# A change to a kernel

A Trainium2 kernel in Tile. Each change is traced through the code before it is run; then its result is given, and at the end why.

## The inputs

From the reference program:

~~~python
D_MODEL = 1024
BATCH = 1
SEQ = 512
DEPTH = 1
DEC_BATCH = 8
DEC_SEQ = 4
PAST_LEN = 1024
PAGE_SIZE = 128
MIX_WIDTH = D_MODEL
HEAD_DIM = 64
RWKV_WIDTH = MIX_WIDTH // 2
RWKV_HEADS = RWKV_WIDTH // HEAD_DIM
ATTN_WIDTH = MIX_WIDTH - RWKV_WIDTH
ATTN_HEADS = ATTN_WIDTH // HEAD_DIM
KV_HEADS = 2
GROUP = ATTN_HEADS // KV_HEADS
DECAY_LORA = 64
AAA_LORA = 64
GATE_LORA = 128
N_RW_COLS = 3 * RWKV_WIDTH + DECAY_LORA + AAA_LORA + GATE_LORA
N_IN_COLS = N_RW_COLS + ATTN_WIDTH + 2 * KV_HEADS * HEAD_DIM
LNX_EPS = 64e-5
WINDOW = 128
ATT_BLOCK = 128
ATTN_SCALE = HEAD_DIM ** -0.5
ROPE_THETA = 500000.0
ROT_DIM = HEAD_DIM // 4
N_META = 16
N_KEYS = 128
N_EXPERTS = N_KEYS * N_KEYS
PEER_HEADS = 8
PEER_TOPK = 16
D_KEY = 256
D_HALF = D_KEY // 2
PEER_BLOCK = 256
NORM_EPS = 1e-5
NEG_INF = -1e30
F32 = jnp.float32
kernel_name = 'hymba_rwkv7_swa_sink_peer_step'
~~~

The reference program's inputs, by name, type and shape:

~~~text
x_prompt: float32 [1, 512, 1024]
x_sample: float32 [8, 4, 1024]
cache_k_win: float32 [1, 8, 128, 2, 64]
cache_v_win: float32 [1, 8, 128, 2, 64]
state_wkv: float32 [1, 8, 8, 64, 64]
state_shift: float32 [1, 8, 1024]
meta_tokens: float32 [16, 1024]
norm1_g: float32 [1, 1024]
w_in: float32 [1, 1024, 2560]
mu_shift: float32 [1, 1792]
w0: float32 [1, 512]
w_lora_w2: float32 [1, 64, 512]
a0: float32 [1, 512]
w_lora_a2: float32 [1, 64, 512]
w_lora_g2: float32 [1, 128, 512]
k_k: float32 [1, 512]
k_a: float32 [1, 512]
r_k: float32 [1, 8, 64]
lnx_w: float32 [1, 512]
lnx_b: float32 [1, 512]
attn_sinks: float32 [1, 8]
w_out: float32 [1, 1024, 1024]
norm2_g: float32 [1, 1024]
w_query: float32 [1, 1024, 2048]
sub_keys: float32 [1, 2, 128, 128]
expert_u: float32 [1, 16384, 1024]
expert_v: float32 [1, 16384, 1024]
final_norm_g: float32 [1024]
~~~

## The kernel

This version passes the check below. Parts that the changes do not touch are left out, as marked.

~~~python
from contextlib import ExitStack
import itertools
import numpy as np
import concourse.bass as bass
import concourse.tile as tile
from concourse import mybir
from concourse._compat import with_exitstack
F32 = mybir.dt.float32
I32 = mybir.dt.int32
U32 = mybir.dt.uint32
AF = mybir.ActivationFunctionType
OP = mybir.AluOpType
AX = mybir.AxisListType
PSUM = bass.MemoryType.PSUM
D = 1024
NM = 16
W = 128
NB = 8
NS = 4
HD = 64
NEG = -1e30
DECAY = float(np.exp(-0.5))
SP = 57
NT = 4
GAT = 6
NC = 568
NA = 256
LAG = 2
WST = 3
UV = 5
AHEAD = 280
RATE_G = 0.8
RATE_D = 2.4
RATE_H = 1.6
LATE = 2
GA = 6
_EARLY = set("m14 pa bt kt AR RW Bn Kn Vn g dx".split())
EARLY = 14
XB = 4
HB = 4
CONSTS = 5
ORD = [12, 13, 4, 5, 6, 7, 0, 1, 2, 3, 8, 9, 10, 11, 14, 15, 16, 17, 18, 19]
BF16 = mybir.dt.bfloat16
F32R = mybir.dt.float32r
def _constants():
# ... lines 46 to 55 left out
    q = np.arange(128)[:, None]
    kk = np.arange(256)[None, :]
    m1 = np.where((q + 128 - kk >= 0) & (q + 128 - kk < W), 0.0, NEG)
    k0 = np.arange(144)[None, :]
    m0 = np.where((q + 16 - k0 >= 0) & (q + 16 - k0 < W), 0.0, NEG)
# ... lines 61 to 65 left out
    ms = np.tile(ms, (4, 1))
# ... lines 67 to 74 left out
    iota16 = np.tile(np.arange(16), (128, 1))
    first = np.tile([0, 16, 32, 40, 48, 52, 56, 60] + list(range(64, 72)), (128, 1))
    hb = (np.arange(128) // 64)
    rks = np.zeros((128, 4, 8))
    for blk in range(4):
        rks[np.arange(128), blk, 2 * blk + hb] = 1.0
    bones = (hb[:, None] == hb[None, :]).astype(np.float32)
    parts = dict(lev=lev, ak=ak, spm=spm, sel=sel, m1=m1, rope=rope, iota16=iota16, first=first,
                 rks=rks, bones=bones, ms=ms, m0=m0, ident=np.eye(128), iota=np.tile(np.arange(128), (128, 1)))
    off, cols = {}, []
    n = 0
    for k, v in parts.items():
        v = np.asarray(v, np.float32)
        off[k] = (n, v.shape[1:])
        cols.append(v.reshape(128, -1))
        n += cols[-1].shape[1]
    return np.ascontiguousarray(np.concatenate(cols, 1)), off
_CONST, _OFF = _constants()
_MSO = _OFF["ms"][0]
def bc(ap, shape):
    return ap.to_broadcast(shape)
@with_exitstack
def hymba_step(ctx, tc, x_prompt, x_sample, cache_k, cache_v, state_wkv, state_shift, meta, norm1_g, w_in, mu, w0,
               w2, a0, a2, g2, k_k, k_a, r_k, lnx_w, lnx_b, sinks, w_out, norm2_g, w_query, sub_keys, eu, ev,
               fin_g, const, y_p, y_s, kw_p, vw_p, wkv_p, sh_p, kw_s, vw_s, wkv_s, sh_s):
    nc = tc.nc
    A, G, T, DM = nc.scalar, nc.gpsimd, nc.tensor, nc.sync
    marks = []
    class V:
        def __getattr__(self, name):
            def op(*args, **kw):
                r = getattr(nc.vector, name)(*args, **kw)
                marks.append(r.ins)
                return r
            return op
    V = V()
    uid = [0]
    def _t(pool, tag, bufs, shape, dt=F32):
        uid[0] += 1
        return pool.tile(list(shape), dt, tag=tag, name=f"{tag}_{uid[0]}", bufs=bufs)
    dr = ctx.enter_context(tc.tile_pool(name="dr", bufs=1, space=bass.MemoryType.DRAM))
    mscr = dr.tile([20, 128, NC], F32, name="mscr")
    hscr = dr.tile([NT, 128, D], F32, name="hscr")
    xscr = dr.tile([NT, 128, D], F32, name="xscr")
    hscr_s = dr.tile([32, D], F32, name="hscr_s")
    xscr_s = dr.tile([32, D], F32, name="xscr_s")
    sscr = dr.tile([32, 16, 128], F32, name="sscr")
    lscr = dr.tile([4, 128, 4, 128], F32, name="lscr")
    yscr = dr.tile([128, 8, 128], F32, name="yscr")
    gscr = dr.tile([16, 128, 128, 8], F32, name="gscr")
    gscr2 = dr.tile([128, 4, 128, 8], F32, name="gscr2")
    p0 = ctx.enter_context(tc.tile_pool(name="p0", bufs=1))
    fr = ctx.enter_context(ExitStack())
    cp = fr.enter_context(tc.tile_pool(name="cp", bufs=1))
    def small(n, kind, dt=F32):
        return _t(p0, "s" + kind, 4 if kind in "ABR" else 9 if kind == "C" else 7, [128, 8], dt)[:, 0:n]
    def gat(shape=(128, D)):
        return _t(p0, "gat", GAT, shape)
    def px2():
        return _t(p0, "x2", 1, [128, D])
    def ph2():
        return _t(p0, "h2", 1, [128, D])
    ident = p0.tile([128, 128], F32, name="ident")
    DM.dma_start(ident, const[:, _OFF["ident"][0]:_OFF["ident"][0] + 128])
    cst = cp.tile([128, _MSO], F32, name="cst")
    def C(name):
        o, shp = _OFF[name]
        n = int(np.prod(shp))
        a = cst[:, o:o + n]
        if len(shp) == 2:
            a = a.rearrange("p (a b) -> p a b", b=shp[1])
        elif len(shp) == 3:
            a = a.rearrange("p (a b c) -> p a b c", b=shp[1], c=shp[2])
        return a
    def transpose(out, in_):
        k = in_.shape[0]
        if in_.shape[1] == 128 and len(in_.shape) == 2:
            T.transpose(out, in_, ident[:k, :k])
        else:
            T.matmul(out, in_, ident[:k, :k], start=True, stop=True)
    few = p0.tile([128, 4], F32, name="few")
    epsn, epsg, half3, one = (few[:, i:i + 1] for i in range(4))
    for t, x in ((epsn, 1e-5), (epsg, 64e-5), (half3, 1.5), (one, 1.0)):
        V.memset(t, x)
    def rms(x, out, rows, g, kind="D", junk=None):
        ss, v, y, a = (small(1, kind)[:rows] for _ in range(4))
        A.activation(out if junk is None else junk, x, AF.Square, accum_out=ss)
        A.activation(y, ss, AF.Sqrt, scale=1.0 / D, bias=epsn[:rows])
        A.activation(v, ss, AF.Identity, scale=1.0 / D, bias=epsn[:rows])
        V.reciprocal(y, y)
        A.activation(a, y, AF.Square)
        A.mul(a, a, v)
        A.activation(a, a, AF.Identity, scale=-0.5, bias=half3[:rows])
        A.mul(y, y, a)
        V.scalar_tensor_tensor(out, x, y, g[:rows], OP.mult, OP.mult)
    hB = [[_t(p0, *(("gat", GAT) if 2 * g + x < GAT else ("x2", 1)), [128, 3, NC + 2 - NA], F32R) for x in range(2)]
          for g in range(3)]
    def project(blk, wt, ws, p, h, n, own, o, c0):
        DM.dma_start(wt, w_in[0][:, blk * 128:(blk + 1) * 128].rearrange("(k p) c -> p k c", p=128))
        wH, wL = ws
        A.copy(wH, wt)
        V.tensor_tensor(wL, wt, wH.bitcast(F32), OP.subtract)
        for k in range(8):
            H, L = h(k)
            for w, x in ((wH, H), (wH, L), (wL, H)):
                T.matmul(p[:, 0:n], w[:, k, :], x, start=(k == 0 and x is H and w is wH), stop=(k == 7 and w is wL))
        if blk < 14:
            A.mul(own[:, 0:n - 1], p[:, 1:n], om_c[:, blk:blk + 1])
            V.scalar_tensor_tensor(o[:, 0:n - 1], p[:, 0:n - 1], mu_c[:, blk:blk + 1], own[:, 0:n - 1], OP.mult, OP.add)
        else:
            A.copy(o[:, 0:n - 1], p[:, 1:n])
        DM.dma_start(mscr[blk][:, c0:c0 + n - 1], o[:, 0:n - 1])
    bones = C("bones")
    iota16, first = p0.tile([128, 16], F32, name="iota16"), p0.tile([128, 16], F32, name="first")
    for t, c in ((iota16, "iota16"), (first, "first")):
        DM.dma_start(t, const[:, _OFF[c][0]:_OFF[c][0] + 16])
    er = fr.enter_context(tc.tile_pool(name="er", bufs=1, side="right"))
    pe = fr.enter_context(tc.tile_pool(name="pe", bufs=1, space=PSUM, side="right"))
    def st(tag, bufs, shape, dt=F32):
        return _t(er if tag in _EARLY else sb, tag, bufs, shape, dt)
    def ax(shape):
        return st("ax", 3, shape)
    def dx(shape):
        return st("dx", 3, shape)
    side, due = [], [0.0]
    def beside(n):
        due[0] += n
        while side and due[0] >= 1.0:
            due[0] -= 1.0
            if next(side[0], None) is None:
                side.pop(0)
        due[0] = min(due[0], 1.0)
    def pA():
        return _t(pe, "pA", 1, [128, 512])
    def pB():
        return _t(pp, "pB", 2, [128, 512])
    def pC():
        return _t(pp, "pC", 2, [128, 512])
    def pD():
        return _t(pp, "pD", 2, [128, 512])
    def pQ():
        return _t(pe, "pQ", 1, [128, 512])
    def h_transposed(h, rows, put, ps):
        for half in range(2):
            p = ps().rearrange("p (a b) -> p a b", a=4)
            for j in range(4):
                k = 4 * half + j
                transpose(p[:, j, 0:rows], h[:rows, k * 128:(k + 1) * 128])
            put(half, p)
    Sst = cp.tile([128, 4, 64], F32, name="Sst")
    Sbd = cp.tile([128, 4, 2, 64], F32, name="Sbd")
    V.memset(Sbd, 0.0)
    def rwkv_prep(c0, n, more=None):
        special, meta_ = n == 40, n == 16
        e = n + 1
        room = [dx([128, D]) for _ in range(3)] if meta_ else None
        scratch = [st("gn", 2, [128, 512]) for _ in range(2)] if meta_ else None
        used = [0]
        pP = pQ if meta_ else pA
        m = room[2][:, 768:992].rearrange("p (a b) -> p a b", b=16) if meta_ else st("m14", 1, [128, 14, 128])[:, :, 0:n]
        for k0, k1 in ((12, 14), (0, 12)) if more else ((0, 14),):
            DM.dma_start(m[:, k0:k1], mscr[k0:k1, :, c0:c0 + n].rearrange("k p c -> p k c"))
        def pat():
            if not meta_:
                return st("pa", 6, [128, 4, 129])
            used[0] += 68
            return scratch[0][:, used[0] - 68:used[0]].rearrange("p (a b) -> p a b", b=17)
        def pa(n_=n):
            return pat()[:, :, 0:n_]
        th = m[0:64, 12, :]
        A.activation(th, th, AF.Tanh)
        if not meta_:
            gT = m[:, 13, :]
            A.activation(gT, gT, AF.Sigmoid)
        pw = pP().rearrange("p (a b) -> p a b", a=4)
        pz = (more or pP)().rearrange("p (a b) -> p a b", a=4)
        for b in range(4):
            T.matmul(pw[:, b, 0:n], lora[0:64, b * 128:(b + 1) * 128], th, start=True, stop=True)
            T.matmul(pz[:, b, 0:n], lora[64:128, b * 128:(b + 1) * 128], m[64:128, 12, :], start=True, stop=True)
        sgt = pat()
        sg = sgt.rearrange("p a b -> p (a b)")[:, 0:4 * e].rearrange("p (a b) -> p a b", a=4)
        G.memset(sg[:, :, 0:1], 0.0)
        a = pa()
        for b in range(4):
            A.activation(sg[:, b, 1:e], pw[:, b, 0:n], AF.Sigmoid, bias=w0_c[:, b:b + 1])
            A.activation(a[:, b, :], pz[:, b, 0:n], AF.Sigmoid, bias=a0_c[:, b:b + 1])
        if special:
            V.memset(sg[:, :, 5:41:5], 0.0)
        cst_ = pat()
        cs = cst_.rearrange("p a b -> p (a b)")[:, 0:4 * e].rearrange("p (a b) -> p a b", a=4)
        for b in range(4):
            V.tensor_tensor_scan(cs[:, b, :], d0s[:, 0:e] if special else bc(one, [128, e]), sg[:, b, :], 0.0, OP.mult, OP.add)
        E1 = pa(e)
        E2 = cs
        if n == 128:
            mid = small(4, "A")
            V.tensor_copy(mid, cs[:, :, 64])
            V.tensor_tensor(cs, cs, bc(mid.unsqueeze(2), [128, 4, e]), OP.subtract)
        A.activation(E1, cs, AF.Exp, scale=-DECAY)
        A.activation(E2, cs, AF.Exp, scale=DECAY)
        xr, xk, xv = m[:, 0:4, :], m[:, 4:8, :], m[:, 8:12, :]
        def bch(c):
            return bc(c.unsqueeze(2), [128, 4, n])
        kk = pa()
        G.tensor_tensor(kk, xk, bch(kk_c), OP.mult)
        sqt = pat()
        sq = sqt.rearrange("p a b -> p (a b)")[:, 0:4 * n].rearrange("p (a b) -> p a b", a=4)
        G.tensor_tensor(sq, kk, kk, OP.mult)
        pss = pP()
        T.matmul(pss[:, 0:4 * n], bones, sq.rearrange("p a b -> p (a b)"), start=True, stop=True)
        A.activation(sq.rearrange("p a b -> p (a b)"), pss[:, 0:4 * n], AF.Sqrt)
        V.tensor_scalar(sq, sq, 1e-12, None, OP.max)
        V.reciprocal(sq, sq)
        V.tensor_tensor(kk, kk, sq, OP.mult)
        if meta_:
            bt, kt = (room[2][:, o:o + 64].rearrange("p (a b) -> p a b", b=n) for o in (512, 576))
            AR = room[2][:, 640:768].rearrange("p (a c b) -> p a c b", a=4, c=2)
        else:
            bt = st("bt", 1, [128, 4, 128])[:, :, 0:n]
            kt = st("kt", 1, [128, 4, 128])[:, :, 0:n]
            if special:
                own = ax([128, D])
                AR = own[:, 672:992].rearrange("p (a c b) -> p a c b", a=4, c=2)
            else:
                AR = st("AR", 1, [128, 4, 2, 128])
        V.scalar_tensor_tensor(kt, a, -1.0, bch(ka_c), OP.add, OP.mult)
        V.scalar_tensor_tensor(kt, kt, 1.0, xk, OP.add, OP.mult)
        if not meta_:
            rk = pa()
            G.tensor_tensor(rk, xr, kt, OP.mult)
        G.tensor_tensor(bt, kk, a, OP.mult)
        V.tensor_tensor(AR[:, :, 0, :], kk, E1[:, :, 0:n], OP.mult)
        G.tensor_tensor(AR[:, :, 1, :], xr, E1[:, :, 1:e], OP.mult)
        V.tensor_tensor(bt, bt, E2[:, :, 1:e], OP.mult)
        V.tensor_tensor(kt, kt, E2[:, :, 1:e], OP.mult)
        bon = gn = None
        if not meta_:
            pbn = pP()
            for b in range(4):
                T.matmul(pbn[:n, 0:8], rk[:, b, :], rksel[:, b, :], start=(b == 0), stop=(b == 3))
            bon = small(8, "B")
            V.tensor_copy(bon[:n], pbn[:n, 0:8])
        if special:
            RW = st("h2T", 1, [128, 2, 8, 64])
            Bn, Kn, Vn, gn = (st(x, 2 if x == "sco0" else 1, [128, 512]) for x in ("sco0", "sco0", "ce", "sco1"))
        elif meta_:
            RW = room[0].rearrange("p (c h d) -> p c h d", c=2, h=8)
            Bn, Kn, Vn = room[1][:, 0:512], room[1][:, 512:1024], room[2][:, 0:512]
        else:
            RW = st("RW", 1, [128, 2, 8, 64])
            Bn, Kn, Vn, gn = (st(x, 1, [128, 512]) for x in ("Bn", "Kn", "Vn", "g"))
        for src, dst in ((AR[:, :, 0, :], None), (bt, Bn), (kt, Kn), (xv, Vn)):
            p = pP()
            for b in range(4):
                transpose(p[:n, b * 128:(b + 1) * 128], src[:, b, :])
            if dst is None:
                A.mul(RW[:n, 1], p[:n].rearrange("p (h d) -> p h d", h=8), -1.0)
            else:
                A.copy(dst[:n], p[:n])
        if not meta_:
            p = pP()
            T.matmul(p[:n, :], gT, g2s, start=True, stop=True)
            A.copy(gn[:n], p[:n])
        if special:
            ends = st("endS", 1, [128, 4, 8])
            V.tensor_copy(ends, E1[:, :, 4:40:5])
        else:
            ends = small(8, "A").rearrange("p (a b) -> p a b", b=2)
            V.tensor_copy(ends[:, :, 0:1], E1[:, :, n:e])
            V.tensor_copy(ends[:, :, 1:2], E2[:, :, 0:1])
        return dict(n=n, own=scratch[1] if meta_ else own if special else None, AR=AR, bt=bt, kt=kt, RW=RW, Bn=Bn, Kn=Kn, Vn=Vn, bon=bon, g=gn, ends=ends)
    def wkv_local(r):
        n, AR, bt, kt, RW = r["n"], r["AR"], r["bt"], r["kt"], r["RW"]
        Bn, Kn, Vn = r["Bn"], r["Kn"], r["Vn"]
        special, meta_ = n == 40, n == 16
        pL = pC if meta_ else pB
        count = {}
        def lt(tag, bufs, *shape):
            if not meta_:
                return st(tag, bufs, [128, *shape, 128])[..., 0:n]
            count[tag] = count.get(tag, -1) + 1
            o = 64 * (dict(LT=0, XT=2, XP=4, AK=6)[tag] + count[tag] % bufs)
            x = r["own"][:, o:o + 64]
            return x.rearrange("p (a b) -> p a b", b=n) if len(shape) == 1 else x.rearrange("p (a c b) -> p a c b", c=2, b=n)
        lev = C("lev")
        m_ak = C("spm")[:n] if special else C("ak")[:n, :, 0:n]
        if special:
            ys = ax([128, D])
            Yl = ys[:, 0:512].rearrange("p (a b) -> p a b", b=64)
        elif not meta_:
            Yl = st("Yl", 1, [128, 8, 64])
        LT, RB, X = [], [], []
        for hg in range(2):
            LTa = lt("LT", 2, 4)
            if special:
                RBT = ys[:, 512 + 160 * hg:672 + 160 * hg].rearrange("p (a b) -> p a b", b=n)
            elif not meta_:
                RBT = st("RB", 2, [128, 4, 128])
            for hb in range(2):
                pb = 64 * hb
                AK = lt("AK", 1, 2, 2)
                pb_ = pL()[:, 0:4 * n].rearrange("p (a b c) -> p a b c", a=2, b=2)
                pk_ = pL()[:, 0:4 * n].rearrange("p (a b c) -> p a b c", a=2, b=2)
                for bl in range(2):
                    blk = 2 * hg + bl
                    rhs = AR[pb:pb + 64, blk]
                    T.matmul(pb_[:n, bl].rearrange("p a n -> p (a n)"), bt[pb:pb + 64, blk, :], rhs, start=True, stop=True)
                    T.matmul(pk_[:n, bl].rearrange("p a n -> p (a n)"), kt[pb:pb + 64, blk, :], rhs, start=True, stop=True)
                V.tensor_tensor(LTa[:n, hb:4:2, :], pb_[:n, :, 0, :], bc(m_ak[:, 0:1, :], [n, 2, n]), OP.mult)
                if not meta_:
                    V.tensor_tensor(RBT[:n, hb:4:2, :], pb_[:n, :, 1, :], bc(m_ak[:, 1:2, :], [n, 2, n]), OP.mult)
                V.tensor_tensor(AK[:n], pk_[:n], bc(m_ak.unsqueeze(1), [n, 2, 2, n]), OP.mult)
                pr = pL()[:, 0:256].rearrange("p (a b c) -> p a b c", a=2, b=2)
                for c in range(1 if meta_ else 2):
                    for bl in range(2):
                        h = 4 * hg + 2 * bl + hb
                        T.matmul(pr[:n, c, bl, :], AK[:n, bl, c, :], Vn[:n, 64 * h:64 * h + 64], start=True, stop=True)
                hs = slice(4 * hg + hb, 4 * hg + hb + 3, 2)
                A.copy(RW[:n, 0, hs, :], pr[:n, 0])
                if not meta_:
                    A.copy(Yl[:n, hs, :], pr[:n, 1])
            LT.append(LTa)
            if not meta_:
                RB.append(RBT)
        def part(x, k, c):
            if n % 2 ** (k + 1):
                return x.unsqueeze(2)
            return x.rearrange("p q (b c w) -> p q b c w", c=2, w=2 ** k)[:, :, :, c, :]
        def put_level(k, hg, src):
            if k == 5 and n == 128:
                for g in range(2):
                    A.copy(X[hg][64 * g:64 * g + 32, :, 64 * g + 32:64 * g + 64], src[64 * g:64 * g + 32, :, g, :])
                return
            o = part(X[hg][:n], k, 1)
            V.copy_predicated(o, bc(part(lev[:n, k:k + 1, 0:n].bitcast(U32), k, 1), list(o.shape)), src)
        def some(k):
            m = n if n % 2 ** (k + 1) else n // 2
            w = n if m == n else 2 ** k
            return pL()[:n, 0:4 * m].rearrange("p (q b w) -> p q b w", q=4, w=w)
        def q4():
            return pL()[:, 0:4 * n].rearrange("p (a b) -> p a b", a=4)
        for hg in range(2):
            XT = lt("XT", 2, 4)
            A.copy(XT[:n], bc(ident[:n, 0:n].unsqueeze(1), [n, 4, n]))
            X.append(XT)
            put_level(0, hg, part(LT[hg][:n], 0, 1))
        for k in range(1, 4 if meta_ else 6):
            xs = []
            for hg in range(2):
                pX = q4()
                for q in range(4):
                    transpose(pX[:n, q, :], X[hg][:n, q, :])
                XP = lt("XP", 2, 4)
                A.copy(XP[:n], pX[:n])
                xs.append(XP)
            for hg in range(2):
                pP, o = some(k), part(xs[hg][:n], k, 0)
                for q in range(4):
                    T.matmul(pP[:, q], LT[hg][:n, q, :], o[:, q], start=True, stop=True)
                A.copy(o, pP)
            for hg in range(2):
                pQ, x = some(k), part(X[hg][:n], k, 1)
                for q in range(4):
                    T.matmul(pQ[:, q], xs[hg][:n, q, :], x[:, q], start=True, stop=True)
                put_level(k, hg, pQ)
        if n == 128:
            xs = []
            for hg in range(2):
                pX = q4()
                for q in range(4):
                    transpose(pX[:, q, :], X[hg][:, q, :])
                XP = st("XP", 2, [128, 4, 128])
                A.copy(XP[0:64, :, 0:64], pX[0:64, :, 0:64])
                xs.append(XP)
            for hg in range(2):
                pP = pL()
                for q in range(4):
                    T.matmul(pP[64:128, 64 * q:64 * q + 64], LT[hg][0:64, q, 64:128], xs[hg][0:64, q, 0:64], start=True,
                             stop=True)
                A.copy(xs[hg][64:128, :, 0:64], pP[64:128, 0:256].rearrange("p (a b) -> p a b", a=4))
            for hg in range(2):
                pQ = pL()
                for q in range(4):
                    T.matmul(pQ[0:64, 64 * q:64 * q + 64], xs[hg][64:128, q, 0:64], X[hg][64:128, q, 64:128], start=True,
                             stop=True)
                A.copy(X[hg][0:64, :, 64:128], pQ[0:64, 0:256].rearrange("p (a b) -> p a b", a=4))
        if meta_:
            for hg in range(2):
                pW = pL()[:, 0:256].rearrange("p (a b) -> p a b", a=4)
                for q in range(4):
                    T.matmul(pW[:n, q, :], X[hg][:n, q, :], RW[:n, 0, 4 * hg + q, :], start=True, stop=True)
                A.copy(RW[:n, 0, 4 * hg:4 * hg + 4, :], pW[:n])
            return None
        out = dict(Yl=Yl, RB=RB)
        if special:
            sx = r["own"]
            W2T = sx[:, 512:512 + 4 * n].rearrange("p (a b) -> p a b", a=4)
            for hg in range(2):
                pW = pL()[:, 0:2 * n].rearrange("p (a b) -> p a b", a=2)
                for q in range(4):
                    pb = 64 * (q % 2)
                    T.matmul(pW[pb:pb + 64, q // 2, :], RW[:n, 1, 4 * hg + q, :], X[hg][:n, q, :], start=True, stop=True)
                A.copy(W2T[:, 2 * hg:2 * hg + 2, :], pW)
            out.update(W2T=W2T, U=sx[:, 0:512])
        for hg in range(2):
            pW = pL().rearrange("p (a b) -> p a b", a=4)
            for q in range(4):
                T.matmul(pW[:n, q, :], X[hg][:n, q, :], RW[:n, :, 4 * hg + q, :], start=True, stop=True)
            A.copy(RW[:n, :, 4 * hg:4 * hg + 4, :], pW[:n].rearrange("p a (c d) -> p c a d", c=2))
        if special:
            return out
        R2T = st("R2T", 1, [128, 4, 128])
        for hg in range(2):
            pR = pL()[:, 0:256].rearrange("p (a b) -> p a b", a=2)
# ... lines 489 to 493 left out
        for blk in range(4):
            for hb in range(2):
                h = 2 * blk + hb
                hc = slice(64 * h, 64 * h + 64)
                o = pS[64 * hb:64 * hb + 64, 64 * blk:64 * blk + 64]
                T.matmul(o, Kn[:, hc], Vn[:, hc], start=True, stop=False)
                T.matmul(o, Bn[:, hc], RW[:, 0, h, :], start=False, stop=True)
        Sl = st("Sl", 1, [128, 4, 64])
        A.copy(Sl, pS[:, 0:256].rearrange("p (a b) -> p a b", a=4))
        M = st("M", 1, [128, 4, 128])
        pM = pL().rearrange("p (a b) -> p a b", a=4)
        for blk in range(4):
            T.matmul(pM[:, blk, :], RW[:, 1, 2 * blk:2 * blk + 2, :].rearrange("p a b -> p (a b)"), Bn[:, 128 * blk:128 * blk + 128], start=True,
                     stop=True)
        V.tensor_tensor(M, pM, bc(bones.unsqueeze(1), [128, 4, 128]), OP.mult)
        G.tensor_tensor(M, M, bc(ident.unsqueeze(1), [128, 4, 128]), OP.add)
        for hg in range(2):
            pY = pL()[:, 0:256].rearrange("p (a b) -> p a b", a=4)
# ... lines 512 to 517 left out
    def gn_out(r, y, ycat):
# ... lines 519 to 523 left out
        V.tensor_scalar(mn, su, 1.0 / HD, None, OP.mult)
        V.tensor_tensor(y3, y3, bc(mn.unsqueeze(2), [n, 8, 64]), OP.subtract)
        sq = st("gn", 2, [128, 8, 64])[:n]
        A.activation(sq, y3, AF.Square)
        vs = small(8, "C")[:n]
        V.tensor_reduce(vs, sq, AX.X, OP.add)
        rs, a = small(8, "C")[:n], small(8, "C")[:n]
        A.activation(rs, vs, AF.Sqrt, scale=1.0 / HD, bias=epsg[:n])
        V.tensor_scalar(vs, vs, 1.0 / HD, epsg[:n], OP.mult, OP.add)
        V.reciprocal(rs, rs)
        V.tensor_tensor(a, rs, rs, OP.mult)
        V.scalar_tensor_tensor(a, a, -0.5, vs, OP.mult, OP.mult)
        V.scalar_tensor_tensor(rs, a, 1.5, rs, OP.add, OP.mult)
        V.tensor_tensor(y3, y3, bc(rs.unsqueeze(2), [n, 8, 64]), OP.mult)
        yf = y[:n]
        G.tensor_tensor(yf, yf, lnw[:n], OP.mult)
        G.tensor_tensor(yf, yf, lnb[:n], OP.add)
        G.tensor_tensor(sq, r["Vn"][:n].rearrange("p (h d) -> p h d", h=8), bc(r["bon"][:n].unsqueeze(2), [n, 8, 64]),
                        OP.mult)
        V.tensor_tensor(y3, y3, sq, OP.add)
        V.tensor_tensor(ycat[:n, 0:512], yf, r["g"][:n], OP.mult)
    def wkv_chain(r, l, ycat):
        ends = r["ends"]
        S0 = st("S0", 1, [128, 4, 64])
        V.tensor_tensor(S0, Sst, bc(ends[:, :, 1:2], [128, 4, 64]), OP.mult)
        for hb in range(2):
            pb = 64 * hb
            A.copy(Sbd[pb:pb + 64, :, hb, :], S0[pb:pb + 64])
        pC_ = pC()[:, 0:256].rearrange("p (a b) -> p a b", a=4)
        for blk in range(4):
# ... lines 554 to 560 left out
        Y = st("gn", 2, [128, 512])
        V.tensor_tensor(Y, pY, l["Yl"].rearrange("p a b -> p (a b)"), OP.add)
        gn_out(r, Y, ycat)
    def meta_state(r):
        n = r["n"]
        pm = pC()
        for blk in range(4):
            for hb in range(2):
                h = 2 * blk + hb
                hc = slice(64 * h, 64 * h + 64)
                o = pm[64 * hb:64 * hb + 64, 64 * blk:64 * blk + 64]
                T.matmul(o, r["Bn"][:n, hc], r["RW"][:n, 0, h, :], start=True, stop=False)
                T.matmul(o, r["Kn"][:n, hc], r["Vn"][:n, hc], start=False, stop=True)
        V.tensor_tensor(Sst, pm[:, 0:256].rearrange("p (a b) -> p a b", a=4), bc(r["ends"][:, :, 0:1], [128, 4, 64]),
                        OP.mult)
    def sample_s0():
        s0 = [dx((128, 2, 512)) for _ in range(2)]
        s0T = [s0[b // 2][:, b % 2, :] for b in range(4)]
        for b in range(NB):
            s0i = st("gn", 2, [64, 512])
            DM.dma_start(s0i.rearrange("p (h j) -> p h j", h=8), state_wkv[0, b].rearrange("h i j -> i h j"))
            p = pC()
            for blk in range(4):
                transpose(p[:, 64 * blk:64 * blk + 64], s0i[:, 128 * blk:128 * blk + 128])
            for q in range(2):
                A.copy(s0[q][:, :, 64 * b:64 * b + 64], p[:, 128 * q:128 * q + 128].rearrange("p (a i) -> p a i", a=2))
        return s0T
    def sample_state(r, l, s0T):
# ... lines 589 to 592 left out
        def of_state(x):
            p = pC()[:, 0:160].rearrange("p (a n) -> p a n", a=4)
            for blk in range(4):
                for hb in range(2):
                    ps = slice(64 * hb, 64 * hb + 64)
                    for b in range(NB):
                        ns = slice(5 * b, 5 * b + 5)
                        T.matmul(p[ps, blk, ns], s0T[blk][ps, 64 * b:64 * b + 64], x[ps, blk, ns], start=True, stop=True)
            o = st("PT", 2, [128, 4, 40])
            A.copy(o, p)
            return o
        U = l["U"]
# ... lines 605 to 611 left out
        for blk in range(4):
            cs = slice(128 * blk, 128 * blk + 128)
            T.matmul(pY[:n, cs], yT[:, blk, :], ident, start=(blk == 0), stop=False, skip_group_check=True)
        for h in range(8):
            hc = slice(64 * h, 64 * h + 64)
# ... lines 617 to 619 left out
        for blk in range(4):
            pS = pC()
            for hb in range(2):
                h = 2 * blk + hb
                pb = 64 * hb
                hc = slice(64 * h, 64 * h + 64)
                uv = st("wst", WST, [128, 2, 512])
                for x, (eng, src) in enumerate(((V, U), (G, Vn))):
                    eng.tensor_tensor(uv[:n, x].rearrange("p (b i) -> p b i", b=8), bc(src[:n, hc].unsqueeze(1), [n, 8, 64]),
                                    bc(sel[:n, 0:8].unsqueeze(2), [n, 8, 64]), OP.mult)
                T.matmul(pS[pb:pb + 64, :], Bn[:n, hc], uv[:n, 0], start=True, stop=False)
                T.matmul(pS[pb:pb + 64, :], Kn[:n, hc], uv[:n, 1], start=False, stop=True)
            sn_ = st("gn", 2, [128, 8, 64])
            V.tensor_tensor(sn_, pS.rearrange("p (b i) -> p b i", b=8), s0T[blk].rearrange("p (b i) -> p b i", b=8), OP.add)
            V.tensor_tensor(sn_, sn_, bc(ends[:, blk, 0:8].unsqueeze(2), [128, 8, 64]), OP.mult)
            for half in range(2):
                p = pC()
# ... lines 637 to 639 left out
                A.copy(sn, p[0:64].rearrange("p (b c) -> p b c", b=4))
                for hb in range(2):
                    DM.dma_start(wkv_s[0, 4 * half:4 * half + 4, 2 * blk + hb].rearrange("b i j -> i b j"),
                                 sn[:, :, 64 * hb:64 * hb + 64])
        ycat = st("PT", 2, [128, 512])
        gn_out(r, yf, ycat)
        return ycat
    kTA = cp.tile([128, 2, 16 + 512], F32, name="kTA")
    vms = cp.tile([16, 128], F32, name="vms")
    def qkv_nat(qk, rows, ti):
# ... lines 650 to 660 left out
        rp = C("rope")
        co = bc(rp[:rows, ti, 0, :].unsqueeze(1), [rows, 10, 8])
        si = bc(rp[:rows, ti, 1, :].unsqueeze(1), [rows, 10, 8])
        uw = st("rope", 1, [128, 2, 10, 2, 8])[:rows]
        u, w = uw[:, 0], uw[:, 1]
# ... lines 666 to 672 left out
    def softmax(S, rows, nk, nh, sk):
        mx = small(nh, "D")[:rows]
        V.tensor_reduce(mx, S, AX.X, OP.max)
        V.tensor_tensor(mx, mx, sk, OP.max)
        nm = small(nh, "D")[:rows]
        V.tensor_scalar(nm, mx, -1.0, None, OP.mult)
# ... lines 679 to 685 left out
        rd = small(nh, "D")[:rows]
        V.reciprocal(rd, su)
        return rd
    def attend_prompt(i, z, zprev, ycat):
# ... lines 690 to 704 left out
        for g in range(2):
            S = ax([128, 4, 256])[:, :, 0:nk]
            for par in range(2):
# ... lines 708 to 714 left out
                A.mul(S[:, par:4:2, :], pv_, 0.125)
            G.tensor_tensor(S, S, bc(mask.unsqueeze(1), [128, 4, nk]), OP.add)
            rd = softmax(S, 128, nk, 4, snk[:, 4 * g:4 * g + 4])
            vc = slice(704 + 64 * g, 768 + 64 * g)
            for hp in range(2):
                PT = st("PT", 2, [128, 2, 2, 128])
# ... lines 721 to 741 left out
                V.tensor_tensor(ycat[:, c0:c0 + 128].rearrange("p (h d) -> p h d", h=2),
                                pO[:, 0:128].rearrange("p (h d) -> p h d", h=2),
                                bc(rd[:, 2 * hp:2 * hp + 2].unsqueeze(2), [128, 2, 64]), OP.mult)
    def attend_sample(zs, yT):
        ckn = ax([128, 8, 128])
# ... lines 747 to 766 left out
        for g in range(2):
            for hl in range(4):
                h = 4 * g + hl
                T.matmul(pq_[64 * g:64 * g + 64, 32 * hl:32 * hl + 32], zs[0:32, 64 * h:64 * h + 64], ident[0:32, 0:32],
                         start=True, stop=True)
        qT = st("qT", 1, [128, 128])
# ... lines 773 to 775 left out
        for g in range(2):
            pb = 64 * g
            S = ax([128, 1, 1056])
# ... lines 779 to 787 left out
            for half in range(2):
# ... lines 789 to 792 left out
                PT = st("PT", 2, [128, 512])
# ... lines 794 to 800 left out
            PT = st("PT", 2, [32, 128])
            A.copy(PT, p[0:32, 0:128])
            T.matmul(pO[:, 0:64], PT, zs[0:32, 704 + 64 * g:768 + 64 * g], start=False, stop=True)
            O = st("so", 2, [128, 64])
            V.tensor_scalar(O, pO[:, 0:64], rd, None, OP.mult)
            po = pC()
            idv = ident.rearrange("p (a b t) -> p a b t", a=2, b=2)
            for par in range(2):
                T.matmul(po[64 * par:64 * par + 64, 0:64], O, idv[:, :, par, :], start=True, stop=True)
            A.copy(yT[:, 4 + 2 * g:6 + 2 * g, :], po[:, 0:64].rearrange("p (a t) -> p a t", a=2))
    def weights(w, nb):
        wt = st("wst", WST, [128, 8, 128])
        DM.dma_start(wt, w[0][:, nb * 128:(nb + 1) * 128].rearrange("(k p) c -> p k c", p=128))
        return wt
    def top16(src, vals, idx):
        V.max(vals[:, 0:8], src)
        V.max_index(idx[:, 0:8], vals[:, 0:8], src)
        V.match_replace(src, vals[:, 0:8], src, -3.0e38)
        V.max(vals[:, 8:16], src)
        V.max_index(idx[:, 8:16], vals[:, 8:16], src)
    held = []
# ... lines 822 to 851 left out
            def put(half, p):
                A.copy(h2T[:, 4 * half:4 * half + 4, c0:c0 + rows], p[:, :, 0:rows])
# ... lines 854 to 881 left out
    def front_tile(kind, shape, dt=F32):
        return st(*dict(vals=("vals", 2), idx=("idxu", 1), top=("top", 1), sel=("sel", 1), sm=("hl", 4), cand=("cand", 2),
                        eq=("ce", 1), d1=("d1", 1))[kind], shape, dt)
    def two_heads(*args):
        steps = head_steps(*args)
        while True:
            try:
                next(steps)
            except StopIteration as e:
                return e.value
    def head_steps(sc, dst, tile_, held=None):
# ... lines 893 to 904 left out
        for c0, a0_, na, nb in ((0, 0, 2, 16), (32, 2, 2, 8), (48, 4, 4, 4), (64, 8, 8, 1)):
            G.tensor_tensor(cand[:, :, c0:c0 + na * nb].rearrange("p h (a b) -> p h a b", b=nb),
                            bc(vals[:, :, 0, a0_:a0_ + na].unsqueeze(3), [128, 2, na, nb]),
                            bc(vals[:, :, 1, 0:nb].unsqueeze(2), [128, 2, na, nb]), OP.add)
        for h in range(2):
            top16(cand[:, h, :], top[:, h0 + h, :], sel[:, h0 + h, :])
# ... lines 911 to 913 left out
        def sm(dt=F32):
            return tile_("sm", [128, n, 16], dt)
# ... lines 916 to 939 left out
        for r, tab, pos, op, val in ((res[0], first, pf, OP.is_le, d1), (res[1], iota16, bf, OP.is_equal, idf[:, :, 1, :])):
            for h in range(0, n, 2):
                eq = tile_("eq", full)
                V.tensor_tensor(eq, bc(tab.unsqueeze(1).unsqueeze(1), full), bc(pos[:, h:h + 2].unsqueeze(3), full), op)
                G.tensor_tensor(eq, eq, bc(val[:, h:h + 2].unsqueeze(2), full), OP.mult)
                V.tensor_reduce(r[:, h:h + 2, :], eq, AX.X, OP.add)
                yield True
# ... lines 947 to 952 left out
        V.tensor_reduce(su, gate, AX.X, OP.add)
        V.reciprocal(rd, su)
        V.tensor_tensor(gate, gate, bc(rd.unsqueeze(2), [128, n, 16]), OP.mult)
    def experts(h2, ei, gate, nk, acc, fresh):
        pre = _t(p0, "pre", 1, [128, 128])
        def rows(w, use):
            held = []
            for k in range(nk):
                r = gat()
                G.indirect_dma_start(out=r, out_offset=None, in_=w[0],
                                     in_offset=bass.IndirectOffsetOnAxis(ap=ei[:, k:k + 1], axis=0))
                held.append((k, r))
                if len(held) > LAG:
                    use(*held.pop(0))
                yield True
            for x in held:
                use(*x)
        def dot(k, u):
            V.tensor_tensor_reduce(out=u, in0=u, in1=h2, scale=1.0, scalar=0.0, op0=OP.mult, op1=OP.add,
                                   accum_out=pre[:, k:k + 1])
# ... lines 973 to 977 left out
        def add(k, v):
            if k == 0 and fresh:
                V.tensor_scalar(acc, v, act[:, 0:1], None, OP.mult)
            else:
                V.scalar_tensor_tensor(acc, v, act[:, k:k + 1], acc, OP.mult, OP.add)
        yield from rows(ev, add)
    def finish(x2, y, rows, dst, gf, kind="F"):
        rms(x2[:rows], y[:rows], rows, gf, kind)
        DM.dma_start(dst, y[:rows])
    def final_g(t):
        G.dma_start(t, fin_g.partition_broadcast(128))
        return t
# ... lines 990 to 994 left out
        def mk():
            box.append(px2())
            return box[0]
# ... lines 998 to 1007 left out
    def tile_experts(i, ei, ga, h2, x2=None):
        def mk():
            if x2 is None:
                box.append(px2())
                G.dma_start(box[0], xscr[i])
            return box[0]
        box = [] if x2 is None else [x2]
        yield from experts(h2, ei, ga, 128, mk, False)
        finish(box[0], gat(), 128, y_p[0, 128 * i:128 * i + 128, :], final_g(gat()))
    def load_qk(c0, n):
        qk = st("qk6", 1, [128, 6, 128])[:, :, 0:n]
        DM.dma_start(qk, mscr[14:20, :, c0:c0 + n].rearrange("k p c -> p k c"))
        return qk
    def sample_qk():
        t = load_qk(0, 40)
        qk = st("PT", 2, [128, 6, 32])
        for j in range(6):
            A.copy(qk[:, j, :].rearrange("p (b s) -> p b s", s=4),
                   t[:, j, :].rearrange("p (b f) -> p b f", f=5)[:, :, 0:4])
        return qk
    def place(c):
        return _t(p0, "ei" + c, 1, [128, 128], I32), _t(p0, "ga" + c, 1, [128, 128])
# ... lines 1030 to 1032 left out
    def ycat(i):
        if i not in ycats:
            ycats[i] = ax([128, D])
        return ycats[i]
    locals_ = {}
    def local(i):
        r = preps.pop(i, None) or rwkv_prep(SP - 1 + 128 * i, 128)
        locals_[i] = r, wkv_local(r)
    def recur(i):
        local(i)
        wkv_chain(*locals_[i], ycat(i))
    def attend(i):
        z = zs[i] = qkv_nat(load_qk(SP - 1 + 128 * i, 128), 128, i)
        if i == 3:
            DM.dma_start(kw_p[0, 0].rearrange("w g d -> w (g d)"), z[:, 512:640])
            DM.dma_start(vw_p[0, 0].rearrange("w g d -> w (g d)"), z[:, 704:832])
        attend_prompt(i, z, zs.get(i - 1), ycat(i))
    def rest(i, places):
        yT = dx([128, 8, 128])
        def put(half, p):
            A.copy(yT[:, 4 * half:4 * half + 4, :], p)
        h_transposed(ycats[i], 128, put, pC)
        it = [(yT, 128, x_prompt[0, 128 * i:128 * i + 128, :], xscr[i] if i else px2(), hscr[i] if i else None, places)]
        if i == 1:
            it.insert(0, (yTs, 32, x_sample.rearrange("b s d -> (b s) d"), xscr_s, hscr_s, sscr))
        mix_and_retrieve(it)
    preps = {}
    rksel = cp.tile([128, 4, 8], F32, name="rksel")
    lora = cp.tile([128, 512], F32, name="lora")
    g2s = cp.tile([128, 512], F32, name="g2s")
    lnw = cp.tile([128, 512], F32, name="lnw")
    lnb = cp.tile([128, 512], F32, name="lnb")
    snk = cp.tile([128, 8], F32, name="snk")
    snks = cp.tile([128, 2], F32, name="snks")
    skT = p0.tile([128, 2, 128], F32, name="skT")
    d0s = cp.tile([128, SP], F32, name="d0s")
    with ExitStack() as px:
        pj = px.enter_context(tc.tile_pool(name="pj", bufs=1))
        pq = px.enter_context(tc.tile_pool(name="pq", bufs=1, space=PSUM))
        def jps(tag="ps", bufs=6):
            return _t(pq, tag, bufs, [128, 512])
        def jx():
            return _t(pj, "x", XB, [128, D])
        g1 = pj.tile([128, D], F32, name="g1")
# ... lines 1077 to 1083 left out
        vec = pj.tile([30, 128], F32, name="vec")
# ... lines 1085 to 1089 left out
        vecs = cp.tile([128, 30], F32, name="vecs")
        A.copy(vecs, pv[:, 0:30])
        om_c = cp.tile([128, 14], F32, name="om_c")
        V.tensor_scalar(om_c, vecs[:, 0:14], -1.0, 1.0, OP.mult, OP.add)
        mu_c, w0_c, a0_c, kk_c, ka_c = vecs[:, 0:14], vecs[:, 14:18], vecs[:, 18:22], vecs[:, 22:26], vecs[:, 26:30]
        hA = [pj.tile([128, 8, NA], F32R, name=f"hA{x}") for x in "HL"]
        zero = pj.tile([128, 8, 1], F32, name="zero")
# ... lines 1097 to 1099 left out
        def transposed(h, half, rows):
            p = jps().rearrange("p (a b) -> p a b", a=4)
            for j in range(4):
                k = 4 * half + j
                transpose(p[:, j, 0:rows], h[:rows, k * 128:(k + 1) * 128])
            return p
        def put(src, dst):
            A.copy(dst[0], src)
            V.tensor_tensor(dst[1], src, dst[0].bitcast(F32), OP.subtract)
        def put_tile(i):
# ... lines 1110 to 1116 left out
            for half in range(2):
                p = transposed(h, half, 128)
                n = min(128, NA - c0)
                if n > 0:
                    put(p[:, :, 0:n], [t[:, 4 * half:4 * half + 4, c0:c0 + n] for t in hA])
                o = max(0, NA - 1 - c0)
                for g in range(3):
                    k0, k1 = max(3 * g, 4 * half), min(3 * g + 3, 4 * half + 4)
                    if o < 128 and k0 < k1:
                        c = c0 + o - NA + 1
# ... lines 1127 to 1140 left out
        def parameters():
            DM.dma_start(cst, const[:, 0:_MSO])
            rkr = pj.tile([4, 128], F32, name="rkr")
            DM.dma_start(rkr, r_k[0].rearrange("(a h) d -> a (h d)", h=2))
            pv = jps()
            transpose(pv[:, 0:4], rkr)
            V.tensor_tensor(rksel, C("rks"), bc(pv[:, 0:4].unsqueeze(2), [128, 4, 8]), OP.mult)
            DM.dma_start(lora[0:64, :], w2[0])
            DM.dma_start(lora[64:128, :], a2[0])
# ... lines 1150 to 1175 left out
    sb = fr.enter_context(tc.tile_pool(name="sb", bufs=1, reuse_waits="tile"))
    pp = fr.enter_context(tc.tile_pool(name="pp", bufs=1, space=PSUM, reuse_waits="tile"))
    def meta_wkv():
        r = rwkv_prep(40, 16)
        wkv_local(r)
        meta_state(r)
    def meta_keys():
        zM = qkv_nat(load_qk(40, 16), 16, 5)
        DM.dma_start(vms, zM[:, 704:832])
        pk = pC()
        for v_ in range(2):
            transpose(pk[:, 64 * v_:64 * v_ + 16], zM[:, 512 + 64 * v_:640 + 64 * v_])
        A.copy(kTA[:, :, 0:16], pk[:, 0:128].rearrange("p (a b) -> p a b", a=2)[:, :, 0:16])
    ycats[0] = ax([128, D])
    def sample_wkv():
        s0T = sample_s0()
        r = rwkv_prep(0, 40)
        l = wkv_local(r)
        ycS = sample_state(r, l, s0T)
        p = pC().rearrange("p (a b) -> p a b", a=4)
        for j in range(4):
            transpose(p[:, j, 0:40], ycS[0:40, 128 * j:128 * j + 128])
        for j in range(4):
            A.copy(yTs[:, j, :].rearrange("p (b s) -> p b s", s=4),
                   p[:, j, 0:40].rearrange("p (b f) -> p b f", f=5)[:, :, 0:4])
    def project_rest():
        n = NC + 2 - NA
        for blk in range(20):
            wt = st("h2T", 1, [128, 8, 128])
            ws = [st("wst", WST, [128, 8, 128], F32R),
                  st("wst", WST, [128, 8, 128], F32R) if blk % 2 else _t(p0, "h2", 1, [128, 8, 128], F32R)]
            project(blk, wt, ws, pD(), lambda k: [t[:, k % 3, :] for t in hB[k // 3]], n, st("ce", 1, [128, n]),
                    st("sco0", 2, [128, n]), NA - 1)
    yTs = st("yTs", 1, [128, 8, 32])
    gather_mark = []
    def first_gathers():
        side.append(tile_experts(0, *pl0, *held))
        gather_mark.append(len(marks))
    def sample_heads():
        sc = st("sco0", 2, [128, 4, 128])
        for kg in range(4):
            DM.dma_start(sc[32 * kg:32 * kg + 32], sscr[:, 4 * kg:4 * kg + 4, :])
        two_heads(sc, [x[:, 0:32] for x in plS], front_tile)
        side.append(sample_experts())
# ... lines 1220 to 1240 left out
    def put(half, p):
        A.copy(yT3[:, 4 * half:4 * half + 4, :], p)
# ... lines 1243 to 1251 left out
    def sel_transposed(i, ps, x):
        p = ps()
        for c in range(3):
            T.transpose(p[:, 128 * c:128 * c + 128], dsel[i][c], ident)
        A.copy(x, p[:, 0:384].rearrange("p (a b) -> p a b", a=3))
        return [x[:, c] for c in range(3)]
    def one_hot_table():
        iot = dt_("aL", 2, [128, 128])
        DM.dma_start(iot, const[:, _OFF["iota"][0]:_OFF["iota"][0] + 128])
        its = dt_("vL", 2, [128, 128, 8], BF16)
        A.copy(its, bc(iot.unsqueeze(2), [128, 128, 8]))
        return its, iot
    def gates(its, sel, ps, put):
        i1T, i2T, gaT = sel
        its, iot = its
# ... lines 1267 to 1269 left out
        for n, t8 in enumerate(range(0, 128, 8)):
            ob = dt_("uL", 2, [128, 128, GA], BF16)
            o0, o1 = dt_("uH", 2, [128, 8, 128]), dt_("vH", 2, [128, 8, 128])
            V.tensor_tensor(o0.rearrange("p t j -> p j t"), its, bc(ib[:, 0, t8:t8 + 8].unsqueeze(1), [128, 128, 8]), OP.is_equal)
            V.tensor_tensor(ob, its[:, :, 0:GA], bc(ib[:, 1, t8:t8 + GA].unsqueeze(1), [128, 128, GA]), OP.is_equal)
            for q0 in (0, 4):
                p = ps()
# ... lines 1277 to 1288 left out
    ND = 256
    dn = ctx.enter_context(tc.tile_pool(name="dn", bufs=1, reuse_waits="tile"))
    dp = ctx.enter_context(tc.tile_pool(name="dp", bufs=1, space=PSUM, reuse_waits="tile"))
    def dt_(tag, bufs, shape, dt=F32):
        return _t(dn, tag, bufs, shape, dt)
    def dps():
        return _t(dp, "w", 4, [128, 512])
    hH = dn.tile([128, 8, ND], F32R, name="dhH")
    hL = dn.tile([128, 8, ND], F32R, name="dhL")
    for i in range(2):
        hn = dt_("uv", UV, [128, 2, D])[:, 0]
        DM.dma_start(hn, hscr[1 + i])
        for half in range(2):
            p = dps().rearrange("p (a b) -> p a b", a=4)
            for j in range(4):
                k = 4 * half + j
                T.transpose(p[:, j, :], hn[:, 128 * k:128 * k + 128], ident)
            o = hH[:, 4 * half:4 * half + 4, 128 * i:128 * i + 128]
            A.copy(o, p)
            V.tensor_tensor(hL[:, 4 * half:4 * half + 4, 128 * i:128 * i + 128], p, o.bitcast(F32), OP.subtract)
    acc = [dp.tile([128, 2, ND], F32, name=f"acc{c}", bufs=1) for c in range(4)]
    euv = eu[0].rearrange("(i j) d -> i j d", j=128)
    evv = ev[0].rearrange("(i j) d -> i j d", j=128)
    def block_in(j):
# ... lines 1313 to 1318 left out
        for half in range(2):
            p = dps().rearrange("p (a b) -> p a b", a=4)
            for q in range(4):
                k = 4 * half + q
                T.transpose(p[:, q, :], un[:, 128 * k:128 * k + 128], ident)
            ks = slice(4 * half, 4 * half + 4)
            A.copy(uH[:, ks, :], p)
# ... lines 1326 to 1346 left out
    def block_v(j, x):
        vH, vL, aH, aL = x
        for d in range(8):
            o = acc[d // 2][:, d % 2, :]
            ds_ = slice(128 * d, 128 * d + 128)
            T.matmul(o, vH[:, ds_], aH, start=(j == 0 and d % 2 == 0), stop=False, skip_group_check=True)
            T.matmul(o, vH[:, ds_], aL, start=False, stop=False, skip_group_check=True)
            T.matmul(o, vL[:, ds_], aH, start=False, stop=(j == 127), skip_group_check=True)
    gA, gB = dt_("gA", 1, [128, 32, 128]), dn.tile([128, 64, 128], F32, name="gB")
    sg = [None]
    def stage(t, p):
        if t % 16 == 0:
            sg[0] = dt_("uv", UV, [128, 16, 16, 8])
        A.copy(sg[0][:, :, t % 16:t % 16 + 4, :], p.rearrange("p (t g j) -> p g t j", t=4, j=8))
        if t % 16 == 12:
            DM.dma_start(gscr[:, :, t - 12:t + 4, :].rearrange("g p t j -> p g (t j)"),
                         sg[0].rearrange("p g t j -> p g (t j)"))
    def keep(t, p):
        if t % 64 == 0:
            sg[0] = dt_("uv", UV, [128, 4, 64, 8])
        pv = p.rearrange("p (t j) -> p j t", t=4)
        A.copy(gA[:, :, t:t + 4], pv[:, 0:32])
        A.copy(gB[:, :, t:t + 4], pv[:, 32:96])
        A.copy(sg[0][:, :, t % 64:t % 64 + 4, :], p.rearrange("p (t g j) -> p g t j", t=4, j=8)[:, 12:16])
        if t % 64 == 60:
            DM.dma_start(gscr2[:, :, t - 60:t + 4, :], sg[0])
    def late_tile(kind, shape, dt=F32):
        return dt_("l" + kind, 4 if kind == "sm" else 2 if kind in ("vals", "cand") else 1, shape, dt)
# ... lines 1375 to 1381 left out
        def weights_of():
            while todo and len(ready) < 2:
                w, n = todo.pop(0)
                wt = dt_("uv", UV, [128, 8, 256])
                DM.dma_start(wt, w[0][:, 256 * n:256 * n + 256].rearrange("(k p) c -> p k c", p=128))
                ready.append(wt)
            return ready.pop(0)
# ... lines 1389 to 1402 left out
        def put(half, p):
            A.copy(h2T[:, 4 * half:4 * half + 4, :], p)
# ... lines 1405 to 1422 left out
    def late_heads():
        half = None
        for g in range(4):
            if g == 2:
                side.append(tile_experts(3, *pl1, held[0]))
            sc = dt_("lsc", 1, [128, 4, 128])
            DM.dma_start(sc, lscr[g])
            half = yield from head_steps(sc, [x[:, 32 * (g & 2):32 * (g & 2) + 64] for x in pl1], late_tile, half if g % 2 else [])
            yield True
        coming[0] = False
# ... lines 1433 to 1436 left out
    its = one_hot_table()
# ... lines 1438 to 1444 left out
    def gate_of(j):
        if j % 8 == 0:
            gl[0] = dt_("gl", 2, [128, 128, 8])
            DM.dma_start(gl[0], gscr[j // 8])
        if j == 44:
            gl[1] = dt_("gA", 1, [128, 4, 128, 8])
            DM.dma_start(gl[1], gscr2)
        own = gA[:, j, :] if j < 32 else gB[:, j - 32, :] if j < 96 else gl[1][:, (j - 96) // 8, :, j % 8]
        return gl[0][:, :, j % 8], own
# ... lines 1454 to 1470 left out
    for i in range(2):
# ... lines 1472 to 1474 left out
        for half in range(2):
            p = dps()
            for q in range(4):
                k = 4 * half + q
                T.transpose(p[:, 128 * q:128 * q + 128], oT[:, k, 128 * i:128 * i + 128], ident)
            xs_ = x2[:, 512 * half:512 * half + 512]
            V.tensor_tensor(xs_, xs_, p, OP.add)
        finish(x2, y, 128, y_p[0, 128 * (i + 1):128 * (i + 1) + 128, :], gfd, "E")
    beside(1000)
_INS = ['x_prompt', 'x_sample', 'cache_k_win', 'cache_v_win', 'state_wkv', 'state_shift', 'meta_tokens', 'norm1_g',
        'w_in', 'mu_shift', 'w0', 'w_lora_w2', 'a0', 'w_lora_a2', 'w_lora_g2', 'k_k', 'k_a', 'r_k', 'lnx_w', 'lnx_b',
        'attn_sinks', 'w_out', 'norm2_g', 'w_query', 'sub_keys', 'expert_u', 'expert_v', 'final_norm_g']
_OUTS = [(1, 512, 1024), (8, 4, 1024), (1, 1, 128, 2, 64), (1, 1, 128, 2, 64), (1, 1, 8, 64, 64), (1, 1, 1024),
         (1, 8, 128, 2, 64), (1, 8, 128, 2, 64), (1, 8, 8, 64, 64), (1, 8, 1024)]
def kernel(**inputs):
# ... lines 1490 to 1493 left out
    for name in _INS:
        a = np.ascontiguousarray(inputs[name])
        arrays[f"in_{name}_dram"] = a
        args.append(nc.dram_tensor(f"in_{name}_dram", a.shape, mybir.dt.from_np(a.dtype), kind="ExternalInput").ap())
    arrays["in_const_dram"] = _CONST
    args.append(nc.dram_tensor("in_const_dram", _CONST.shape, F32, kind="ExternalInput").ap())
    for i, shape in enumerate(_OUTS):
        args.append(nc.dram_tensor(f"out_{i}_dram", shape, F32, kind="ExternalOutput").ap())
# ... lines 1502 to 1506 left out
~~~

## The check

Each version is built for the chip and then run in the instruction-level simulator with its race detector on. The run must end, and the outputs must be finite and agree with the reference within bounds. A version can fail by a data race, a semaphore race, a deadlock, NaN or inf, wrong values, a read of memory that it has not written, or a refusal by the build. The simulator fills memory that was never written with NaN and refuses most reads of bytes that still belong to an earlier tile. Tile gives a tile its slot at its first write; tiles of one tag take their slots in the order in which the code first writes them, while other ready work may be reordered; a deadlock over slots is found when the kernel is built.

## Change 1, to the kernel above

~~~diff
--- before.py
+++ after.py
@@ -281,11 +281,16 @@
         sq = sqt.rearrange("p a b -> p (a b)")[:, 0:4 * n].rearrange("p (a b) -> p a b", a=4)
         G.tensor_tensor(sq, kk, kk, OP.mult)
         pss = pP()
-        T.matmul(pss[:, 0:4 * n], bones, sq.rearrange("p a b -> p (a b)"), start=True, stop=True)
-        A.activation(sq.rearrange("p a b -> p (a b)"), pss[:, 0:4 * n], AF.Sqrt)
-        V.tensor_scalar(sq, sq, 1e-12, None, OP.max)
-        V.reciprocal(sq, sq)
-        V.tensor_tensor(kk, kk, sq, OP.mult)
+        for b in range(4):
+            T.matmul(pss[32 * b:32 * b + 32, 0:n], bones[:, 48:80], sq[:, b, :], start=True, stop=True)
+        nrm = sq[:, 0, :]
+        A.activation(nrm, pss[:, 0:n], AF.Sqrt)
+        V.tensor_scalar(nrm, nrm, 1e-12, None, OP.max)
+        V.reciprocal(nrm, nrm)
+        pss = pP()[:, 0:4 * n].rearrange("p (a b) -> p a b", a=4)
+        for b in range(4):
+            T.matmul(pss[:, b, :], bc(ident[:, 32 * b:32 * b + 32:16].unsqueeze(2), [128, 2, 64]), nrm, start=True, stop=True)
+        V.tensor_tensor(kk, kk, pss, OP.mult)
         if meta_:
             bt, kt = (room[2][:, o:o + 64].rearrange("p (a b) -> p a b", b=n) for o in (512, 576))
             AR = room[2][:, 640:768].rearrange("p (a c b) -> p a c b", a=4, c=2)
~~~

### Trace

1. The single hunk sits in `rwkv_prep`.
   - The `[128,128]` `bones` matmul over `4*n` columns becomes four matmuls. Their stationary is `bones[:, 48:80]`, their moving operand `sq[:, b, :]`, and their outputs `pss[32*b:32*b+32, 0:n]`.
   - `Sqrt`, max and reciprocal now act on `nrm = sq[:, 0, :]` only.
   - A second `pP()` tile (tag `pA`, or `pQ` for meta, one buffer) receives four broadcast matmuls from `ident` columns.
   - The last multiply reads that PSUM tile where it read `sq`.

2. What does `bones[:, 48:80]` sum? `hb = arange(128)//64` and `bones[i,j]` is 1 where `hb[i]==hb[j]`. Columns 48..63 carry head half 0 and columns 64..79 carry half 1, so the stationary is K=128, M=32. Output rows 0..15 sum partitions 0..63 and rows 16..31 sum partitions 64..127. For block b they land at partitions 32b..32b+15 and 32b+16..32b+31. For b=0 that is 0..31, for b=1 32..63, and for b=3 96..127. Every sum is the old one, held in 16 copies instead of 64.

3. Are these outputs legal at partitions 32, 64 and 96? The Trainium skill on TensorE gives the column tile as the output's start partition, among 0, 32, 64 and 96, with the output on `32j:32j+32`. M=32 fits one strip exactly. The operands start at SBUF partition 0, so the row position is 0 with K=128. The remaining uncertainty is a builder check on start 96. No printed line takes a matmul output there, and the skill's rule permits it.

4. Does `start=True` in one of the four damage another? All write bank columns 0..n-1 in different quadrants. The zero region by the skill's PSUM page is the bank times the written quadrants, so b=1 clears bits only on partitions 32..63. Each matmul is also its own complete group, with nothing to accumulate later. On simultaneous writes, the four are different column tiles of one row position, the case that page allows in one bank.

5. Could the `Sqrt` read unwritten PSUM? It reads `pss[:, 0:n]`, 128 partitions. Four outputs of 32 partitions cover 0..127, and each covers all n columns, for n=16, 40 and 128. Nothing reads columns n..511. Closed by the count 4*32=128.

6. `nrm` overwrites `sq[:, 0, :]`, which the b=0 matmul reads. Can the activation land first? It reads partitions that all four matmuls wrote, and Tile tracks both that dependency and the write-after-read on `sq`. Blocks 1 to 3 of `sq` go unused afterwards, and the old last reader of them, `V.tensor_tensor(kk, kk, sq, ...)`, is replaced. For meta, `sq` lies in `scratch[0]`. Six pieces of 68 columns have been taken there (`sgt`, `a`, `cst_`, `E1`, `kk`, `sqt`), 408 of 512, with 64 used in the last. No new piece is taken.

7. What do the broadcast matmuls select? `ident[:, 32*b:32*b+32:16]` has two columns: 0,16 for b=0; 32,48 for b=1; 96,112 for b=3. After `unsqueeze(2)` and broadcast to `[128,2,64]` the stationary has 128 columns, and column m selects partition 32b+16*(m//64). Output row m of block b is therefore the reciprocal norm of head half m//64 of block b. Step 2 placed half 0 at 32b..32b+15 and half 1 at 32b+16..32b+31, so the rows match.

8. Is a stationary operand with dimensions 2 and 64, the last of step 0, acceptable? Dim 0 still steps partitions, and the later dims are element steps inside the row, 16 and 0, which an engine access pattern can express. Here `ident` is F32, so FWL and its step limits are absent. `transpose` sends an `in_` whose shape is not two-dimensional to `T.matmul` as stationary, and `T.matmul(pW[:n, q, :], ..., RW[:n, :, 4 * hg + q, :], ...)` mixes a 2-D output with a 3-D moving operand. Those lines show a design for extra dims, though they do not prove the zero step is accepted in the stationary. The refusal risk remains small.

9. Do zeros of `ident` meet NaN or inf in `nrm`? All 128 rows of `nrm` are written. Sums of squares are nonnegative, max with 1e-12 bounds the divisor, and the reciprocal is at most 1e12. Zero times finite is zero, so each output is the one chosen value plus zeros, in fp32 operands.

10. Does the extra one-buffer `pP()` tile create a slot cycle? The first `pss` is last read by `Sqrt`. The second `pss` is first written by a matmul that needs `nrm`, which is derived from that `Sqrt`. The later tile's write therefore already follows the earlier tile's last read. Its own last reader is the multiply into `kk`, which needs no later PSUM tile. The next tile of the tag (`pbn`, or the transpose `p` for meta) waits on that multiply only. No cycle exists for `pA` or `pQ`.

11. Space and shape of the second tile: `pP()[:, 0:4*n]` viewed as `[128,4,n]` is 64, 160 or 512 fp32 columns. The last is 2048 bytes, one bank. The four `start=True` writes use disjoint columns b*n..b*n+n-1 on all quadrants. A later clear touches bits and not data, and no group continues, so all four blocks survive.

12. The final multiply has `kk` in SBUF and `pss` in PSUM, on VectorE. Only one tensor input is in PSUM, within the skill's limit, and the output is SBUF fp32. Shapes are `[128,4,n]` on each side. Both inputs start at partition 0, so no mismatched quadrants arise.

13. `marks` counts Vector calls for `gather_mark`. The old block had max, reciprocal and multiply; the new one has the same three. Any index taken from that list is unshifted. Lines using it are partly left out, but the count is equal.

14. Weighing: mapping, coverage, accumulation bits, slot order and operand memories all close. The riskiest new accesses are the output at partition 96 and the zero-step stationary. The first is closed by the 0/32/64/96 column-tile rule, the second by the free-dimension steps of an operand. The forecast is a pass, with a build refusal as the main alternative.

Verdict before the run: it passes the check (chance of passing: 85 in 100).

### Result

The version was refused by the build.

~~~text
AssertionError: matmul: the stationary operand (lhsT) lowers to [[128, 128], [16, 2], [0, 64]], which must be a [K, M] pattern with exactly one free dimension (got 3 dims including the partition dim); slice or rearrange lhsT so its free dims merge (the compiler back end: "RHS AP can only have one free dimension")
  line 1508, in kernel: hymba_step(tc, *args)
  line 1176, in hymba_step: preps[0] = rwkv_prep(SP - 1, 128, jps)
  line 292, in rwkv_prep: T.matmul(pss[:, b, :], bc(ident[:, 32 * b:32 * b + 32:16].unsqueeze(2), [128, 2, 64]), nrm, start=True, stop=True)
~~~

## Trying a fix

The message refuses the stationary operand of the second group of matmuls. Its pattern is partition step 128, count 128, then `[16, 2]` and `[0, 64]`. The first free pair comes from `ident[:, 32 * b:32 * b + 32:16]`, the second from `bc` after `unsqueeze(2)`. The two pairs, with steps 16 and 0, do not merge, so two free dimensions remain where the stationary operand may have one. Step 8 weighed this access and called the risk small. The call in change 1 sets it off. A repair must deliver the same 128 output rows with one free dimension per stationary. Splitting by head half does it: column 32b+16*hb repeated 64 times, written to partitions 64*hb..64*hb+63. This needs no SBUF selector tile. The other stationary, `bones[:, 48:80]`, has one free dimension.

~~~diff
--- before.py
+++ after.py
@@ -290,5 +290,7 @@
         pss = pP()[:, 0:4 * n].rearrange("p (a b) -> p a b", a=4)
         for b in range(4):
-            T.matmul(pss[:, b, :], bc(ident[:, 32 * b:32 * b + 32:16].unsqueeze(2), [128, 2, 64]), nrm, start=True, stop=True)
+            for hb in range(2):
+                c = 32 * b + 16 * hb
+                T.matmul(pss[64 * hb:64 * hb + 64, b, :], bc(ident[:, c:c + 1], [128, 64]), nrm, start=True, stop=True)
         V.tensor_tensor(kk, kk, pss, OP.mult)
         if meta_:
~~~

Each stationary now has partitions and one free pair, `[0, 64]`. Eight matmuls fill both 64-partition halves of four blocks; the starts 0 and 64 match those of `pm` in `meta_state`. Half 0 reads row 32b and half 1 reads row 32b+16, as the sums were placed. Every group is complete in one matmul, so later clears of bits harm nothing. No tile is added. What remains is a refusal of the zero step itself, or a later fault hidden so far. Chance of passing: 84 in 100.

The patched version passed the check.

The run confirms that one free dimension per stationary is accepted, a zero step included, and that the values agree; the patched version was not run on a chip. It cures the fault for the check and keeps the change whole: four sums into 32-partition strips and the broadcast through PSUM. It gives up only the single broadcast matmul per block, eight matmuls now standing for four. No other printed place needs the same mending.

## Why change 1 failed

The rule that decides comes from the message: a matmul's stationary operand must be a [K, M] pattern with exactly one free dimension. Being expressible as an engine access pattern is not enough. Before the change these lines were protected because their one stationary operand was the whole `bones`, a two-dimensional operand with a single free dimension, and the reciprocal reached `kk` through SBUF with no broadcast matmul.

On a chip. The build refuses this version, so no program exists and nothing reaches a chip.

The trace in hindsight. Step 8 went wrong. It raised the right operand, "a stationary operand with dimensions 2 and 64, the last of step 0", then leaned on a general statement about engine access patterns and on two weak examples. `RW[:n, :, 4 * hg + q, :]` is a moving operand and says nothing about lhsT. The `transpose` fallback shows a call path, not that two unmergeable free dimensions are accepted. Its worry was the zero step, which the patched version keeps and which passed; the number of free dimensions decided. Step 14 then counted the point as closed although step 8 had left a refusal possible.

A hint was printed: in the M computation the stationary is `RW[:, 1, 2 * blk:2 * blk + 2, :].rearrange("p a b -> p (a b)")`, flattened to one free dimension. The broadcast pair cannot be flattened so.

Step 3's forecast on the output at partition 96 holds: the four sums into 32-partition strips stand unchanged in the patched version, which passed.

To carry over. When a change builds a matmul's stationary operand from a slice, a broadcast or a rearranged view, lower it to [step, count] pairs and check that the free dimensions merge into one. A moving operand with more dimensions is no evidence for it.
